# A change to a kernel

A Trainium2 kernel in raw Bass for eight cores. Each change is traced through the code before it is run; then its result is given, and at the end why.

## The inputs

From the reference program:

~~~python
D_MODEL = 1024
BATCH = 8
SEQ = 2048
DEPTH = 1
Q_BLOCK = 128
POOL_WIDTH = D_MODEL // 2
POOL_WINDOWS = (2, 4, 8, 16)
N_POOL_GROUPS = len(POOL_WINDOWS)
POOL_GROUP = POOL_WIDTH // N_POOL_GROUPS
SB_HEAD_DIM = 64
SB_HEADS = (D_MODEL // 2) // SB_HEAD_DIM
SB_WIDTH = SB_HEADS * SB_HEAD_DIM
IN_WIDTH = POOL_WIDTH + 3 * SB_WIDTH
N_BRANCHES = 2
D_FF = 4 * D_MODEL
RMS_EPS = 1e-6
def setup_inputs(seed: int = 0) -> dict:
    key = jax.random.key(seed)
    ks = jax.random.split(key, 20)
    f32 = jnp.float32
    nrm = lambda k, shape, fan_in: jax.random.normal(k, shape, f32) * (fan_in ** -0.5)
    gain = lambda k, n: 1.0 + 0.02 * jax.random.normal(k, (n,), f32)
    return {
        "x": jax.random.normal(ks[0], (BATCH, SEQ, D_MODEL), f32),
        "g_pre_mix": gain(ks[1], D_MODEL),
        "w_in": nrm(ks[2], (D_MODEL, IN_WIDTH), D_MODEL),
        "w_pool_mix": nrm(ks[3], (N_POOL_GROUPS, POOL_GROUP, POOL_GROUP), POOL_GROUP),
        "pool_scale": gain(ks[4], POOL_WIDTH),
        "w_br_pool": nrm(ks[5], (POOL_WIDTH, D_MODEL), POOL_WIDTH),
        "w_br_sb": nrm(ks[6], (SB_WIDTH, D_MODEL), SB_WIDTH),
        "w_gate": nrm(ks[7], (D_MODEL, N_BRANCHES * D_MODEL), D_MODEL),
        "b_gate": 0.01 * jax.random.normal(ks[8], (N_BRANCHES * D_MODEL,), f32),
        "w_out": nrm(ks[9], (D_MODEL, D_MODEL), D_MODEL),
        "g_post_mix": gain(ks[10], D_MODEL),
        "g_pre_mlp": gain(ks[11], D_MODEL),
        "w_up": nrm(ks[12], (D_MODEL, D_FF), D_MODEL),
        "w_down": nrm(ks[13], (D_FF, D_MODEL), D_FF),
        "g_post_mlp": gain(ks[14], D_MODEL),
    }
~~~

## The kernel

This version passes the check below. Parts that the changes do not touch are left out, as marked.

~~~python
import numpy as np
import ml_dtypes
from contextlib import ExitStack
import concourse.bass as bass
import concourse.mybir as mybir
from concourse.bass_utils import run_bass_kernel_spmd
F32 = mybir.dt.float32
BF16 = mybir.dt.bfloat16
I32 = mybir.dt.int32
AF = mybir.ActivationFunctionType
ALU = mybir.AluOpType
S = 2048
D = 1024
NT = S // 128
NP = 4
EPS = 1e-6
MAGIC = 1597463007.0
WIN = (2, 4, 8, 16)
NB = 3
UNITS = []
# ... lines 21 to 33 stand in the diff
            UNITS.append(("GA", _p, _dc, 0))
            UNITS.append(("GB", _p, _dc, 0))
        if _p == 0 and _dc in (1, 2):
            _add("PM", _dc - 1, 4)
        if _dc:
            UNITS.append(("BP", _p, _dc - 1, 0))
            UNITS.append(("BS", _p, _dc - 1, 0))
    if _p + 2 < NP:
        _add("T1", _p + 2, 4)
    for _t in range(4):
        _add("O", _p, 2, _t)
    if _p + 2 < NP:
        for _kind in "UQKV":
            _add(_kind, _p + 2, 4)
    _add("T2", _p, 4)
    if _p + 2 < NP:
        _add("PM", _p + 2, 4)
    _add("UP", _p, 32)
    for _half in range(2):
        for _pair in range(2):
            for _j in range(4):
                UNITS.append(("DN", _p, 2 * _pair, 4 * _half + _j))
                UNITS.append(("DN", _p, 2 * _pair + 1, 4 * _half + _j))
AT_U = {u: n for n, u in enumerate(UNITS)}
COST = {"T1": 1.5, "T2": 1.5, "PM": 1, "BP": 4, "BS": 4}
BANK = {}
DONE = {}
ACTS = {}
VECS = {}
# ... lines 63 to 65 left out
for _u in UNITS:
    _kind, _p, _i, _j = _u
    _first, _last = (_j % 4 == 0, _j % 4 == 3) if _kind == "DN" else (True, True)
    if _first:
        BANK[_u] = len(FREED)
        FREED.append(None)
    else:
# ... lines 73 to 79 stand in the diff
            _na += 1
            FREED[BANK[_u]] = ("a", _na)
        if _kind == "UP":
            _nr += 1
    DONE[_u], ACTS[_u], VECS[_u], RELS[_u] = _nd, _na, _nv, _nr
CHUNKS = []
CHUNK_OF = {}
def _chunk(key, units):
# ... lines 88 to 95 stand in the diff
    for _dh in range(2):
        _chunk(("o", _dh), [("O", _p, _dh, t) for t in range(4)])
    if _p + 2 < NP:
        for _c, _kind in enumerate("UQKV"):
            _chunk(("win", _c), [(_kind, _p + 2, i, 0) for i in range(4)])
    for _f in range(8):
        _chunk(("up", _f), [("UP", _p, 4 * _f + i, 0) for i in range(4)])
    for _half in range(2):
        for _j in range(4):
            _chunk(("dn", 4 * _half + _j), [("DN", _p, t, 4 * _half + _j) for t in range(4)])
# ... lines 106 to 120 stand in the diff
        for _q in range(4):
            for _c in range(_p, -1, -1):
                STEPS.append(dict(p=_p, hp=_hp, q=_q, c=_c, diag=_c == _p, c0=128 * _q if _c == _p else 0,
                                  first=_q == 0 and _c == _p, last=_q == 3 and _c == 0, grp=4 * _p + _hp))
NST = len(STEPS)
NSLOT = NST + 4
END_OF = [max(n for n, t in enumerate(STEPS) if t["p"] == p) for p in range(NP)]
# ... lines 128 to 134 stand in the diff
        done = got = 0.0
        for u in range(a, b + 1):
            done += COST.get(UNITS[u][0], 8)
            while n < last and (got + w[n - first]) / share <= done / total + 1e-9:
                got += w[n - first]
                n += 1
            out[u] = n
    for u in range(1, len(UNITS)):
        out[u] = max(out[u], out[u - 1])
    return out
SLOTS = _slots()
for _p in range(NP):
    assert SLOTS[AT_U[("BS", _p, 0, 0)] - 1] >= END_OF[_p] + 5, (_p, SLOTS[AT_U[("BS", _p, 0, 0)] - 1], END_OF[_p])
    if _p > 1:
        assert SLOTS[AT_U[("V", _p, 3, 0)]] <= END_OF[_p - 1] + 1
def build_nc():
    nc = bass.Bass("TRN2", target_bir_lowering=False)
    def dram_in(name, shape, dt=F32):
        return nc.dram_tensor(name, list(shape), dt, kind="ExternalInput").ap()
    x_d = dram_in("x", [S, D])
    w_d = {"win": dram_in("w_in", [4, 128, 4096]), "g": dram_in("w_gb", [8, 128, 3072]), "o": dram_in("w_out", [2, 128, 4096]),
           "up": dram_in("w_up", [8, 128, 4096]), "dn": dram_in("w_down", [8, 128, 4096])}
    wpm_d = dram_in("w_pool_mix", [4, 128, 128])
    gains_d = dram_in("gains", [4, 128, D])
    pscale_d = dram_in("pscale", [128, 4])
    bgate_d = dram_in("bgate", [128, 16])
    invcnt_d = dram_in("invcnt", [128, 64])
# ... lines 162 to 168 stand in the diff
            return es.enter_context(nc.sbuf_tensor(name, list(shape), dt))
        def sem(name):
            return es.enter_context(nc.semaphore(name))
        KT_ = sb("KT", [128, 8192], BF16)
        VV_ = sb("VV", [128, 8192], BF16)
        QT_ = sb("QT", [128, 4096], BF16)
        HT_ = sb("HT", [128, 8192], BF16)
        OT_ = sb("OT", [128, 4096], BF16)
        YP_ = sb("YP", [128, 4096], BF16)
        ATB = sb("ATB", [128, 16384], BF16)
        H2_ = sb("H2", [128, 4096], BF16)
        WS = sb("WS", [128, 16384], BF16)
        RR_ = sb("RR", [128, 2052], F32)
        AA_ = sb("AA", [128, 3072], BF16)
        AS_ = sb("AS", [128, 2048], BF16)
        MSK = sb("MSK", [128, 512], F32)
        GN = sb("GN", [128, 4096], F32)
        X1 = sb("X1", [128, 4096], F32)
        HB = sb("HB", [128, 2048], BF16)
        JK = sb("JK", [128, 1024], BF16)
        IDN = sb("IDN", [128, 128], BF16)
        WPM = sb("WPM", [128, 512], BF16)
        PSC = sb("PSC", [128, 4], F32)
# ... lines 192 to 198 stand in the diff
        PD = [es.enter_context(nc.psum_tensor("pd%d" % i, [128, 512], F32)) for i in range(NB)]
        KT = KT_[:].rearrange("p (c t) -> p c t", c=4)
        VV = VV_[:].rearrange("p (t e) -> p t e", t=16)
        QT = [QT_[:, i * 2048:(i + 1) * 2048].rearrange("p (c t) -> p c t", c=4) for i in range(2)]
        HT = [HT_[:, i * 4096:(i + 1) * 4096].rearrange("p (k t) -> p k t", k=8) for i in range(2)]
        OT = [OT_[:, i * 2048:(i + 1) * 2048].rearrange("p (c t) -> p c t", c=4) for i in range(2)]
        YP = [YP_[:, i * 2048:(i + 1) * 2048].rearrange("p (c t) -> p c t", c=4) for i in range(2)]
# ... lines 206 to 217 left out
        OS = [ATf[:, 2048 + t * 1024:3072 + t * 1024] for t in range(4)]
        FFS = [H2f[:, t * 512:(t + 1) * 512] for t in range(4)]
        G1, G2, G3, G4 = [GN[:, i * 1024:(i + 1) * 1024] for i in range(4)]
        def x1(t):
            return X1[:, t * 1024:(t + 1) * 1024]
# ... lines 223 to 227 left out
            return ATB[:, 2048:4096] if p == 1 else ATB[:, 0:2048]
        def upool(p, i):
            if p == 1:
                return X1[:, i * 528:(i + 1) * 528]
            return ATf[:, 6144 + i * 528:6672 + i * 528] if i < 3 else H2f[:, (i - 3) * 528:(i - 2) * 528]
        def bank(u):
# ... lines 234 to 240 stand in the diff
            base = (CHUNK_OF[u] % 4) * 4096 + b * 128
            return WS[:, base:base + n]
        s_idn, s_msk, s_icn, s_psc, s_bgt, s_wpm = sem("idn"), sem("msk"), sem("icn"), sem("psc"), sem("bgt"), sem("wpm")
        s_gain = [sem("gain%d" % i) for i in range(4)]
        s_x = [sem("xin%d" % i) for i in range(NT)]
# ... lines 246 to 263 stand in the diff
            if BANK[u] >= NB:
                kind, n = FREED[BANK[u] - NB]
                e.wait_ge(da if kind == "a" else dv, n)
        def released(e, m):
            kind, p, i, j = CHUNKS[m][1]
            if kind == "DN" and j % 4 < 3:
                e.wait_ge(dnc, 6 * p + 3 * (j // 4) + j % 4 + 1)
# ... lines 271 to 277 stand in the diff
                e.wait_ge(s_v[m % 4], 16 * (m // 4 + 1 - n))
        def tensor(e):
            def attend(n):
                if n < NST:
                    t = STEPS[n]
                    p, hp, q, c, c0 = t["p"], t["hp"], t["q"], t["c"], t["c0"]
                    if n == 0 or STEPS[n - 1]["p"] != p:
                        e.wait_ge(da, ACTS[("K", p, 3, 0)])
                    if n:
                        e.wait_ge(sc_d, 2 * n - 1)
                    for hd in range(2):
                        rows = slice(64 * hd, 64 * hd + 64)
                        i = e.matmul(PZ[(2 * n + hd) % 3][:, c0:512], QT[p % 2][rows, hp, q * 128:q * 128 + 128],
                                     KT[rows, hp, c * 512 + c0:c * 512 + 512], start=True, stop=True)
                    i.then_inc(qk_d, 1)
                m = n - 2
                if 0 <= m < NST:
                    t = STEPS[m]
# ... lines 296 to 303 left out
                if 0 <= m < NST:
                    t = STEPS[m]
                    hp, q, c, b0 = t["hp"], t["q"], t["c"], t["c0"] // 128
                    e.wait_ge(ev_d, m + 1)
                    if t["first"] and t["grp"]:
                        e.wait_ge(ot_d, t["grp"])
                    if t["first"] and t["hp"] == 0:
                        e.wait_ge(da, ACTS[("V", t["p"], 3, 0)])
                    for b in range(b0, 4):
                        for hd in range(2):
                            i = e.matmul(PO[64 * hd:64 * hd + 64, q * 128:q * 128 + 128],
                                         VV[:, 4 * c + b, (2 * hp + hd) * 64:(2 * hp + hd) * 64 + 64],
                                         AS[m % 2][:, hd, b * 128:b * 128 + 128], start=t["first"] and b == b0,
# ... lines 317 to 323 stand in the diff
                    freed(e, u)
                if u in CHUNK_OF and OPENS[CHUNK_OF[u]] == u:
                    landed(e, CHUNK_OF[u])
                if kind in ("T1", "T2"):
                    e.wait_ge(hb1 if kind == "T1" else hb6, 4 * p + a + 1)
                    for k in range(8):
                        i = e.transpose(bank(u).bitcast(BF16)[:, k * 128:(k + 1) * 128], HBS[a % 2][:, k * 128:(k + 1) * 128], IDN[:])
                elif kind in ("Q", "K", "U"):
                    e.wait_ge(da, ACTS[("T1", p, 3, 0)])
                    for k in range(8):
                        i = e.matmul(bank(u), wblk(u, 4 * k + a), HT[p % 2][:, k, :], start=k == 0, stop=k == 7)
                elif kind == "V":
# ... lines 336 to 341 stand in the diff
                    for k in range(8):
                        i = e.matmul(bank(u), wblk(u, (0 if kind == "GA" else 8) + k), HT[p % 2][:, k, :], start=k == 0, stop=k == 7)
                elif kind in ("BP", "BS"):
                    src = YP[p % 2] if kind == "BP" else OT[p % 2]
                    if a == 0 and kind == "BP":
                        e.wait_ge(da, ACTS[("PM", p, 3, 0)])
                    elif a == 0:
                        e.wait_ge(ot_d, 4 * p + 4)
                    for k in range(4):
                        i = e.matmul(bank(u), wblk(u, (16 if kind == "BP" else 20) + k), src[:, k, :], start=k == 0, stop=k == 3)
                elif kind == "O":
                    for k in range(8):
                        if a == 0 and j == 0 and k in (0, 6, 7):
                            e.wait_ge(mt_d, 8 * p + max(6, k + 1))
                        i = e.matmul(bank(u), MT[:, k, j * 128:(j + 1) * 128], wblk(u, 4 * k, 512), start=k == 0, stop=k == 7)
                elif kind == "UP":
                    if a == 0:
                        e.wait_ge(da, ACTS[("T2", p, 3, 0)])
                    for k in range(8):
                        i = e.matmul(bank(u), wblk(u, 8 * (a % 4) + k), H2[:, k, :], start=k == 0, stop=k == 7)
                else:
                    if j < 4 and a == 0:
                        e.wait_ge(dv, VECS[("UP", p, 8 * j + 7, 0)])
                    for f in range(8):
                        i = e.matmul(bank(u), AT[:, 8 * (j % 4) + f, a * 128:(a + 1) * 128], wblk(u, 4 * f, 512),
                                     start=j % 4 == 0 and f == 0, stop=j % 4 == 3 and f == 7)
                if kind != "DN" or j % 4 == 3:
                    i.then_inc(dmm, 1)
                elif a == 3:
                    i.then_inc(dnc, 1)
                for k in range(SLOTS[n - 1] if n else 0, SLOTS[n]):
                    attend(k)
        def scalar(e):
# ... lines 375 to 381 stand in the diff
            def square_x1(p, t):
# ... lines 383 to 388 stand in the diff
                    for hd in range(2):
                        z = PZ[(2 * n + hd) % 3][:, c0:512]
                        e.activation(z, z, AF.Sigmoid, scale=-1.0).then_inc(sg_d, 1)
                m = n - 2
                if 0 <= m < NST:
                    c0 = STEPS[m]["c0"]
                    e.wait_ge(tr_d, m + 1)
# ... lines 396 to 419 stand in the diff
                    dst = HT[p % 2] if kind == "T1" else H2
                    if kind == "T2" and a == 0 and p + 2 < NP:
                        e.wait_ge(plt, 4 * p + 12)
                    e.activation(dst[:, :, a * 128:(a + 1) * 128], bank(u).bitcast(BF16).rearrange("p (k t) -> p k t", k=8),
                                 AF.Copy).then_inc(da, 1)
                elif kind == "Q":
                    e.activation(QT[p % 2][:, a, :], bank(u), AF.Copy, scale=0.125).then_inc(da, 1)
                elif kind == "K":
                    e.activation(KT[:, a, p * 512:(p + 1) * 512], bank(u), AF.Copy).then_inc(da, 1)
                elif kind == "V":
                    e.activation(VV[:, 4 * p + a, :], bank(u), AF.Copy).then_inc(da, 1)
                elif kind == "U":
                    if a == 0:
                        e.wait_ge(hb1, 8 if p < 2 else 4 * p + 4)
                    e.activation(upool(p, a)[:, 0:512], bank(u), AF.Copy).then_inc(da, 1)
                elif kind == "PM":
# ... lines 436 to 449 stand in the diff
                elif kind == "UP":
                    if a >= 2:
                        e.wait_ge(dv, VECS[("UP", p, a - 2, 0)])
                    e.activation(HALF[a % 2], bank(u), AF.Relu).then_inc(rel, 1)
                elif kind == "DN" and j == 3:
                    e.activation(FFS[a], bank(u), AF.Copy).then_inc(da, 1)
                    e.wait_ge(da, ACTS[u])
                    square(("da", 4 * p + a), FFS[a], st(MSA, 4 * p + a), JK[:, 0:512])
                elif kind == "DN" and j == 7:
                    square(("db", 4 * p + a), bank(u), st(MSB, 4 * p + a), JK[:, 0:512])
                for k in range(SLOTS[n - 1] if n else 0, SLOTS[n]):
                    attend(k)
        def vector(e):
            k = 0
            def chain(i):
                nonlocal k
# ... lines 466 to 484 stand in the diff
            def norm_x1(p, t):
                if t >= 2:
# ... lines 487 to 540 stand in the diff
                        e.wait_ge(sc_d, 2 * n)
                    for hd in range(2):
                        e.wait_ge(sg_d, 2 * n + hd + 1)
                        e.tensor_tensor_scan(out=r[:, hd, c0 + 1:513], data0=PZ[(2 * n + hd) % 3][:, c0:512],
                                             data1=MSK[:, 0:512 - c0], initial=1.0 if t["diag"] else prev[:, hd, 512:513],
                                             op0=ALU.mult, op1=ALU.max if t["diag"] else ALU.bypass).then_inc(sc_d, 1)
# ... lines 547 to 562 stand in the diff
                    e.wait_ge(da, ACTS[("GA" if b == 0 else "GB", p, a, 0)])
                    if a >= 2:
                        e.wait_ge(mt_d, 8 * p + a - 1)
                    e.tensor_tensor(out=PRD[a % 2][b], in0=bank(u), in1=SIG[a % 2][b], op=ALU.mult).then_inc(dv, 1)
# ... lines 567 to 583 stand in the diff
                    e.wait_ge(dmm, DONE[u])
                    e.wait_ge(rel, RELS[u])
                    e.tensor_tensor(out=AT[:, a, :], in0=bank(u), in1=HALF[a % 2], op=ALU.mult).then_inc(dv, 1)
                elif kind == "DN" and j == 7:
# ... lines 588 to 595 stand in the diff
                                           op1=ALU.mult).then_inc(dv, 1)
                    e.scalar_tensor_tensor(out=FFS[a], in0=FFS[a], scalar=st(RD, i), in1=G4[:, 0:512], op0=ALU.mult,
                                           op1=ALU.mult).then_inc(dfa, 1)
                for m in range(SLOTS[n - 1] if n else 0, SLOTS[n]):
                    attend(m)
        def pool(e):
            def cast(m):
# ... lines 603 to 610 stand in the diff
                if n >= 2:
                    e.wait_ge(su_d, n - 1)
                if t["diag"]:
                    e.memset(RR[n % 2][:, :, t["c0"]:t["c0"] + 1], 1.0).then_inc(rc_d, 1)
                else:
                    e.tensor_copy(RR[n % 2][:, :, 0:1], RR[(n - 1) % 2][:, :, 512:513]).then_inc(rc_d, 1)
            def attend(n):
                if n < NST:
                    r, c0 = RR[n % 2], STEPS[n]["c0"]
                    e.wait_ge(sc_d, 2 * n + 2)
                    if n + 1 < NST:
                        first_column(n + 1)
                    if n >= 3:
                        e.wait_ge(tr_d, n - 2)
                    e.wait_ge(rc_d, n + 1)
# ... lines 626 to 646 stand in the diff
                    e.wait_ge(dfa, 4 * p + a + 1)
                    e.tensor_tensor(out=x1(a)[:, 0:512], in0=FFS[a], in1=x1(a)[:, 0:512], op=ALU.add).then_inc(fin, 1)
                for k in range(SLOTS[n - 1] if n else 0, SLOTS[n]):
                    attend(k)
                if u in CHUNK_OF and CHUNKS[CHUNK_OF[u]][1] == u:
# ... lines 652 to 671 stand in the diff
                p = last[1]
                if kind == "g" and i == 4 and p + 2 < NP:
                    if p == 0:
                        e.wait_ge(plt, 8)
                    else:
                        e.wait_ge(dmm, DONE[("DN", p - 1, 3, 7)])
                        e.wait_ge(fin, 8 * p)
                    for t in range(4):
                        load_x(4 * p + 8 + t)
                if kind == "g" and i == 5 and p:
                    for t in range(4):
                        e.wait_ge(fin, 8 * p - 6 + 2 * t)
                        e.dma_start(out=out_d[(4 * p - 4 + t) * 128:(4 * p - 3 + t) * 128, :], in_=x1(t)).then_inc(s_out, 16)
                if kind == "g" and i == 7:
                    if p == 0:
                        for b in range(1, 4):
                            e.dma_start(out=GN[:, b * 1024:(b + 1) * 1024], in_=gains_d[b]).then_inc(s_gain[b], 16)
                    else:
                        e.wait_ge(s_out, 64 * p)
# ... lines 691 to 707 stand in the diff
            e.wait_ge(s_out, 16 * NT)
        with nc.Block() as block:
            block.tensor(tensor)
            block.scalar(scalar)
            block.vector(vector)
# ... lines 713 to 716 left out
def _consts():
# ... lines 718 to 724 left out
    for g, w in enumerate(WIN):
# ... lines 726 to 728 left out
def _turn(a):
    return np.ascontiguousarray(a.reshape(NP, 512, D)[:, ::-1].reshape(S, D))
# ... lines 731 to 733 left out
def kernel(x, g_pre_mix, w_in, w_pool_mix, pool_scale, w_br_pool, w_br_sb, w_gate, b_gate,
# ... lines 735 to 742 left out
    gains = np.stack([np.broadcast_to(f(g)[None, :], (128, D)) for g in
                      (g_pre_mix, g_post_mix, g_pre_mlp, g_post_mlp)]).copy()
# ... lines 745 to 749 left out
    up = f(w_up).reshape(8, 128, 8, 4, 128).transpose(2, 1, 3, 0, 4).reshape(8, 128, 4096)
    down = f(w_down).reshape(4, 8, 128, 2, 512).transpose(3, 0, 2, 1, 4).reshape(8, 128, 4096)
    shared = {
        "w_in": _columns(f(w_in), 4), "w_gb": np.ascontiguousarray(w_gb), "w_out": _columns(f(w_out), 2),
        "w_up": np.ascontiguousarray(up), "w_down": np.ascontiguousarray(down), "w_pool_mix": f(w_pool_mix),
# ... lines 755 to 760 left out
~~~

## The check

Each version is built for the chip and then run in the instruction-level simulator with its race detector on. The run must end, and the outputs must be finite and agree with the reference within bounds. A version can fail by a data race, a semaphore race, a deadlock, NaN or inf, wrong values, a read of memory that it has not written, or a refusal by the build. The simulator fills memory that was never written with NaN and refuses most reads of bytes that still belong to an earlier tile.

## Change 1, to the kernel above

~~~diff
--- before.py
+++ after.py
@@ -21,13 +21,11 @@
 def _add(kind, p, n, j=0):
     for i in range(n):
         UNITS.append((kind, p, i, j))
-_add("T1", 0, 4)
-_add("Q", 0, 4)
-_add("T1", 1, 4)
-_add("Q", 1, 4)
-for _kind in "VKU":
-    _add(_kind, 0, 4)
-    _add(_kind, 1, 4)
+for _p in range(2):
+    for _kind in ("T1", "Q", "K", "V"):
+        _add(_kind, _p, 4)
+for _p in range(2):
+    _add("U", _p, 4)
 for _p in range(NP):
     for _dc in range(9):
         if _dc < 8:
@@ -73,7 +71,7 @@
         BANK[_u] = BANK[(_kind, _p, _i, _j - 1)]
     if _last:
         _nd += 1
-        if _kind in ("BP", "BS", "UP") or (_kind == "DN" and _j == 7):
+        if _kind in ("BP", "BS", "UP", "O") or (_kind == "DN" and _j == 7):
             _nv += 1
             FREED[BANK[_u]] = ("v", _nv)
         else:
@@ -88,8 +86,8 @@
     for u in units:
         CHUNK_OF[u] = len(CHUNKS)
     CHUNKS.append((key, units[-1]))
-for _c, _kind in enumerate("QVKU"):
-    _chunk(("win", (1, 3, 2, 0)[_c]), [(_kind, p, i, 0) for p in range(2) for i in range(4)])
+for _c, _kind in enumerate("QKVU"):
+    _chunk(("win", (1, 2, 3, 0)[_c]), [(_kind, p, i, 0) for p in range(2) for i in range(4)])
 for _p in range(NP):
     for _dc in range(8):
         _chunk(("g", _dc), [(k, _p, _dc, 0) for k in ("GA", "GB", "BP", "BS")])
@@ -106,15 +104,19 @@
 FIRST_USE = {}
 for _m, (_key, _u) in enumerate(CHUNKS):
     FIRST_USE.setdefault(_key, _m)
-SCRATCH = {k: i for i, k in enumerate(sorted(FIRST_USE, key=lambda k: FIRST_USE[k]))}
 OPENS = {}
 for _u in UNITS:
     if _u in CHUNK_OF:
         OPENS.setdefault(CHUNK_OF[_u], _u)
 def is_cast(m):
-    return FIRST_USE[CHUNKS[m][0]] == m
-def stores_before(m):
+    return FIRST_USE[CHUNKS[m][0]] == m and CHUNKS[m][0][0] in ("win", "g", "o")
+def casts(m):
     return sum(1 for i in range(m % 4, m + 1, 4) if is_cast(i))
+COPIES = [("win", c) for c in range(4)] + [("up", f) for f in range(8)] + [("dn", j) for j in range(8)]
+COPIES += [("g", dc) for dc in range(8)] + [("o", dh) for dh in range(2)]
+COPY_AT = [(k, p, i, 0) for k, p in (("Q", 1), ("K", 1), ("V", 1), ("U", 0), ("U", 1)) for i in (0, 2)]
+COPY_AT += [("BS", 0, 6, 0), ("BS", 0, 7, 0)] + [(k, 2, i, 0) for k in "UQKV" for i in (0, 2)]
+COPY_AT += [("UP", 0, 2 * i, 0) for i in range(10)]
 STEPS = []
 for _p in range(NP):
     for _hp in range(4):
@@ -128,7 +130,7 @@
 def _slots():
     out = [0] * len(UNITS)
     n = 0
-    for lo, hi, first, last in ((("K", 0, 3, 0), ("GB", 0, 1, 0), 0, 21), (("GA", 0, 2, 0), ("DN", 2, 3, 6), 21, NSLOT)):
+    for lo, hi, first, last in ((("V", 0, 0, 0), ("GB", 0, 1, 0), 0, 21), (("GA", 0, 2, 0), ("DN", 2, 3, 6), 21, NSLOT)):
         a, b = AT_U[lo], AT_U[hi]
         w = [0.3 + (512 - STEPS[k]["c0"]) / 512 if k < NST else 0.5 for k in range(first, last)]
         total, share = sum(COST.get(UNITS[u][0], 8) for u in range(a, b + 1)), sum(w)
@@ -162,7 +164,7 @@
     ident_d = dram_in("ident", [128, 128], BF16)
     msk_d = dram_in("msk", [128, 512])
     out_d = nc.dram_tensor("out", [S, D], F32, kind="ExternalOutput").ap()
-    wbf_d = nc.dram_tensor("wbf", [len(SCRATCH), 128, 4096], BF16).ap()
+    wbf_d = nc.dram_tensor("wbf", [len(COPIES), 128, 4096], BF16).ap()
     es = ExitStack()
     with es:
         def sb(name, shape, dt):
@@ -192,7 +194,7 @@
         BGT = sb("BGT", [128, 16], F32)
         ICN = sb("ICN", [128, 64], F32)
         UH = sb("UH", [128, 64], F32)
-        ST = sb("ST", [128, 176], F32)
+        ST = sb("ST", [128, 192], F32)
         PZ = [es.enter_context(nc.psum_tensor("pz%d" % i, [128, 512], F32)) for i in range(3)]
         PT = es.enter_context(nc.psum_tensor("pt", [128, 1024], BF16))
         PO = es.enter_context(nc.psum_tensor("po", [128, 512], F32))
@@ -234,7 +236,7 @@
             return PD[BANK[u] % NB][:]
         def st(base, i, n=1):
             return ST[:, base + i:base + i + n]
-        MS1, MSO, MSX, MSA, MSB, R1, RO, RX, RD, VA, VB, T16 = 0, 16, 32, 48, 64, 80, 96, 112, 128, 144, 148, 152
+        MS1, MSO, MSP, MSX, MSA, MSB, R1, RO, RX, RD, VA, VB, T16 = 0, 16, 32, 48, 64, 80, 96, 112, 128, 144, 160, 164, 168
         def slot(m):
             return WS[:, (m % 4) * 4096:(m % 4) * 4096 + 4096]
         def wblk(u, b, n=128):
@@ -246,18 +248,20 @@
         s_r = [sem("resid%d" % i) for i in range(4)]
         s_w = [sem("wslot%d" % i) for i in range(4)]
         s_v = [sem("wback%d" % i) for i in range(4)]
-        s_c = [sem("wcopy%d" % i) for i in range(4)]
+        s_c = [sem("wcopy%d" % i) for i in range(len(COPIES))]
         s_out = sem("out")
         dmm, da, dv, rel, dnc = sem("dense_mm"), sem("dense_act"), sem("dense_vec"), sem("relu"), sem("down_chunk")
-        sq, hb1, hb6, so, xa, mt_d, plt, vs = (sem("squares"), sem("h"), sem("h2"), sem("out_norm"), sem("x1"), sem("merged"),
-                                               sem("pooled"), sem("vec_chain"))
+        sq, hb1, hb6, xa, mt_d, plt, vs = (sem("squares"), sem("h"), sem("h2"), sem("x1"), sem("merged"), sem("pooled"),
+                                           sem("vec_chain"))
         dfa, dfb, fin = sem("down_a"), sem("down_b"), sem("final")
         qk_d, sg_d, rc_d, sc_d, su_d = sem("qk"), sem("sig"), sem("carry"), sem("scan"), sem("att")
         tr_d, ev_d, av_d, ot_d = sem("att_tr"), sem("att_ev"), sem("av"), sem("ot")
         order = [("x", i) for i in range(8)]
         for p in range(NP):
             order += [("x", 4 * p + 8 + t) for t in range(4) if p + 2 < NP]
-            order += [("o", 4 * p + t) for t in range(4)] + [("x1", 4 * p + t) for t in range(4)]
+            for t in range(4):
+                order += [("o", 4 * p + t), ("p", 4 * p + t)]
+            order += [("x1", 4 * p + t) for t in range(4)]
             order += [("da", 4 * p + t) for t in range(4)] + [("db", 4 * p + t) for t in range(4)]
         nsq = {k: i + 1 for i, k in enumerate(order)}
         def freed(e, u):
@@ -271,7 +275,7 @@
             else:
                 e.wait_ge(dmm, DONE[CHUNKS[m][1]])
         def landed(e, m):
-            n = stores_before(m)
+            n = casts(m)
             if is_cast(m):
                 e.wait_ge(s_w[m % 4], 16 * n)
             else:
@@ -317,7 +321,6 @@
                                          stop=c == 0 and b == 3, skip_group_check=True)
                     i.then_inc(av_d, 1)
             e.wait_ge(s_idn, 16)
-            e.wait_ge(s_wpm, 16)
             for n, u in enumerate(UNITS):
                 kind, p, a, j = u
                 if kind != "DN" or j % 4 == 0:
@@ -336,6 +339,8 @@
                     for k in range(8):
                         i = e.matmul(bank(u), HT[p % 2][:, k, a * 128:(a + 1) * 128], wblk(u, 4 * k, 512), start=k == 0, stop=k == 7)
                 elif kind == "PM":
+                    if p == 0 and a == 0:
+                        e.wait_ge(s_wpm, 16)
                     e.wait_ge(plt, 4 * p + a + 1)
                     i = e.matmul(bank(u), WPM[:, a * 128:(a + 1) * 128], plt_of(p)[:, a * 512:(a + 1) * 512], start=True, stop=True)
                 elif kind in ("GA", "GB"):
@@ -375,7 +380,7 @@
             def square(key, src, dst, junk):
                 if nsq[key] > 1:
                     e.wait_ge(sq, nsq[key] - 1)
-                e.activation(junk, src, AF.Square, scale=1.0 / 32, accum_out=dst).then_inc(sq, 1)
+                e.activation(junk, src, AF.Square, scale=0.5, accum_out=dst).then_inc(sq, 1)
             def square_x(i):
                 e.wait_ge(s_x[i], 16)
                 square(("x", i), xs(i), st(MS1, i), JK[:])
@@ -383,6 +388,10 @@
                 e.wait_ge(xa, 4 * p + t + 1)
                 square(("x1", 4 * p + t), x1(t), st(MSX, 4 * p + t), JK[:])
             def attend(n):
+                m = n - 4
+                if 0 <= m < NST and STEPS[m]["last"]:
+                    e.wait_ge(av_d, m + 1)
+                    e.activation(OT[STEPS[m]["p"] % 2][:, STEPS[m]["hp"], :], PO[:], AF.Copy).then_inc(ot_d, 1)
                 if n < NST:
                     c0 = STEPS[n]["c0"]
                     e.wait_ge(qk_d, n + 1)
@@ -396,24 +405,21 @@
                     if m >= 2:
                         e.wait_ge(av_d, m - 1)
                     e.activation(AS[m % 2][:, :, c0:512], PT3[:, :, c0:512], AF.Copy).then_inc(ev_d, 1)
-                m = n - 4
-                if 0 <= m < NST and STEPS[m]["last"]:
-                    e.wait_ge(av_d, m + 1)
-                    e.activation(OT[STEPS[m]["p"] % 2][:, STEPS[m]["hp"], :], PO[:], AF.Copy).then_inc(ot_d, 1)
             square_x(0)
             square_x(1)
-            e.wait_ge(s_psc, 16)
-            e.wait_ge(s_bgt, 16)
             for n, u in enumerate(UNITS):
                 kind, p, a, j = u
-                if kind == "T1" and p == 0 and a < 2:
-                    square_x(2 + a)
+                if kind == "T1" and p == 0 and a == 0:
+                    square_x(2)
+                    square_x(3)
                 if kind == "Q" and p == 0:
                     square_x(4 + a)
                 if kind == "GA" and 2 <= a < 6 and p + 2 < NP:
                     square_x(4 * p + 8 + a - 2)
-                if kind == "K" and p >= 2:
-                    square_x1(p - 2, a)
+                b = UNITS[n - 5]
+                if b[0] == "O" and b[1] < 2 and b[2] == 1 and b[3] % 2:
+                    square_x1(b[1], b[3] - 1)
+                    square_x1(b[1], b[3])
                 if kind != "DN" or j % 4 == 3:
                     e.wait_ge(dmm, DONE[u])
                 if kind in ("T1", "T2"):
@@ -436,14 +442,14 @@
                     e.activation(YP[p % 2][:, a, :], bank(u), AF.Copy, scale=PSC[:, a:a + 1]).then_inc(da, 1)
                 elif kind in ("GA", "GB"):
                     b = 0 if kind == "GA" else 1
+                    if p == 0 and a == 0 and b == 0:
+                        e.wait_ge(s_psc, 16)
+                        e.wait_ge(s_bgt, 16)
                     if a >= 2:
                         e.wait_ge(dv, VECS[("BP" if b == 0 else "BS", p, a - 2, 0)])
                     e.activation(SIG[a % 2][b], bank(u), AF.Sigmoid, bias=BGT[:, 8 * b + a:8 * b + a + 1]).then_inc(da, 1)
                 elif kind == "O":
-                    e.activation(OS[j][:, a * 512:(a + 1) * 512], bank(u), AF.Copy).then_inc(da, 1)
-                    if a == 1:
-                        e.wait_ge(da, ACTS[u])
-                        square(("o", 4 * p + j), OS[j], st(MSO, 4 * p + j), JK[:])
+                    square(("o" if a == 0 else "p", 4 * p + j), bank(u), st(MSO if a == 0 else MSP, 4 * p + j), JK[:, 0:512])
                     if a == 1 and j == 3 and p >= 2:
                         for t in range(4):
                             square_x1(p, t)
@@ -466,19 +472,26 @@
                 k += 1
                 i.then_inc(vs, 1)
                 e.wait_ge(vs, k)
-            def rsqrt(v, y, w):
+            def rsqrt(v, y, w, n):
                 chain(e.tensor_scalar(out=y.bitcast(I32), in0=v.bitcast(I32), scalar1=-0.5, scalar2=MAGIC, op0=ALU.mult, op1=ALU.add))
-                for _ in range(2):
-                    chain(e.tensor_tensor(out=w, in0=y, in1=y, op=ALU.mult))
-                    chain(e.scalar_tensor_tensor(out=w, in0=w, scalar=-0.5, in1=v, op0=ALU.mult, op1=ALU.mult))
-                    chain(e.scalar_tensor_tensor(out=y, in0=w, scalar=1.5, in1=y, op0=ALU.add, op1=ALU.mult))
-            def rstd(ms, out, i, n):
-                chain(e.tensor_scalar(out=st(VA, 0, n), in0=st(ms, i, n), scalar1=EPS, scalar2=None, op0=ALU.add))
-                rsqrt(st(VA, 0, n), st(out, i, n), st(VB, 0, n))
+                for c in (-3.0, -12.0):
+                    if n == 1:
+                        chain(e.tensor_scalar(out=w, in0=y, scalar1=y, scalar2=v, op0=ALU.mult, op1=ALU.mult))
+                    else:
+                        chain(e.tensor_tensor(out=w, in0=y, in1=y, op=ALU.mult))
+                        chain(e.tensor_tensor(out=w, in0=w, in1=v, op=ALU.mult))
+                    chain(e.scalar_tensor_tensor(out=y, in0=w, scalar=c, in1=y, op0=ALU.add, op1=ALU.mult))
+            def rstd(out, i, n, ms, more=None):
+                if more is None:
+                    chain(e.tensor_scalar(out=st(VA, 0, n), in0=st(ms, i, n), scalar1=256 * EPS, scalar2=None, op0=ALU.add))
+                else:
+                    chain(e.scalar_tensor_tensor(out=st(VA, 0, n), in0=st(ms, i, n), scalar=256 * EPS, in1=st(more, i, n),
+                                                 op0=ALU.add, op1=ALU.add))
+                rsqrt(st(VA, 0, n), st(out, i, n), st(VB, 0, n), n)
             def norm_x(i, stats):
                 e.wait_ge(sq, nsq[("x", i + stats - 1 if stats else i)])
                 if stats:
-                    rstd(MS1, R1, i, stats)
+                    rstd(R1, i, stats, MS1)
                 if i % 4 >= 2 or i in (4, 5):
                     e.wait_ge(dmm, DONE[("T1", (i - 2) // 4, (i - 2) % 4, 0)])
                 e.scalar_tensor_tensor(out=HBS[i % 2], in0=xs(i), scalar=st(R1, i), in1=G1, op0=ALU.mult, op1=ALU.mult).then_inc(hb1, 1)
@@ -487,54 +500,54 @@
                     e.wait_ge(dmm, DONE[("T2", p, t - 2, 0)])
                 e.scalar_tensor_tensor(out=HBS[t % 2], in0=x1(t), scalar=st(RX, 4 * p + t), in1=G3, op0=ALU.mult,
                                        op1=ALU.mult).then_inc(hb6, 1)
-            def norm_out(p):
-                e.wait_ge(sq, nsq[("o", 4 * p + 3)])
-                rstd(MSO, RO, 4 * p, 4)
-                for t in range(4):
-                    e.scalar_tensor_tensor(out=OS[t], in0=OS[t], scalar=st(RO, 4 * p + t), in1=G2, op0=ALU.mult,
-                                           op1=ALU.mult).then_inc(so, 1)
-            def begin_x1(p):
-                e.wait_ge(sq, nsq[("x1", 4 * p + 3)])
-                rstd(MSX, RX, 4 * p, 4)
-                norm_x1(p, 0)
-                norm_x1(p, 1)
-            def pooling(p, g):
-                e.wait_ge(da, ACTS[("U", p, g, 0)])
-                if p == 0 and g == 0:
-                    e.wait_ge(hb1, 8)
-                    e.wait_ge(s_icn, 16)
+            def rstd_out(p, t):
+                e.wait_ge(sq, nsq[("p", 4 * p + t + 1)])
+                rstd(RO, 4 * p + t, 2, MSO, MSP)
+            def add_out(p, t):
+                e.wait_ge(s_r[t], 16 * (p + 1))
+                e.wait_ge(dv, VECS[("O", p, 1, t)])
+                e.scalar_tensor_tensor(out=x1(t), in0=OS[t], scalar=st(RO, 4 * p + t), in1=x1(t), op0=ALU.mult, op1=ALU.add).then_inc(xa, 1)
+            def rstd_x1(p, t):
+                e.wait_ge(sq, nsq[("x1", 4 * p + t + 1)])
+                rstd(RX, 4 * p + t, 2, MSX)
+            def pooling(p, g, part):
                 u, sa, sb_ = upool(p, g), upool(p, 4), upool(p, 5)
                 out = plt_of(p)[:, g * 512:(g + 1) * 512]
-                if p == 0:
-                    chain(e.memset(u[:, 512:528], 0.0))
+                cv = sb_ if g in (1, 3) else sa
+                if part == 0:
+                    e.wait_ge(da, ACTS[("U", p, g, 0)])
+                    if p == 0 and g == 0:
+                        e.wait_ge(hb1, 8)
+                        e.wait_ge(s_icn, 16)
+                    if p == 0:
+                        chain(e.memset(u[:, 512:528], 0.0))
+                    else:
+                        chain(e.tensor_copy(u[:, 512:528], UH[:, g * 16:(g + 1) * 16]))
+                    if p < NP - 1:
+                        chain(e.tensor_copy(UH[:, g * 16:(g + 1) * 16], u[:, 0:16]))
+                    chain(e.tensor_tensor(out=sa[:, 0:527], in0=u[:, 0:527], in1=u[:, 1:528], op=ALU.add))
+                elif part == 1:
+                    if g >= 1:
+                        chain(e.tensor_tensor(out=sb_[:, 0:525], in0=sa[:, 0:525], in1=sa[:, 2:527], op=ALU.add))
+                    if g >= 2:
+                        chain(e.tensor_tensor(out=sa[:, 0:521], in0=sb_[:, 0:521], in1=sb_[:, 4:525], op=ALU.add))
                 else:
-                    chain(e.tensor_copy(u[:, 512:528], UH[:, g * 16:(g + 1) * 16]))
-                if p < NP - 1:
-                    chain(e.tensor_copy(UH[:, g * 16:(g + 1) * 16], u[:, 0:16]))
-                chain(e.tensor_tensor(out=sa[:, 0:527], in0=u[:, 0:527], in1=u[:, 1:528], op=ALU.add))
-                cv = sa
-                if g >= 1:
-                    chain(e.tensor_tensor(out=sb_[:, 0:525], in0=sa[:, 0:525], in1=sa[:, 2:527], op=ALU.add))
-                    cv = sb_
-                if g >= 2:
-                    chain(e.tensor_tensor(out=sa[:, 0:521], in0=sb_[:, 0:521], in1=sb_[:, 4:525], op=ALU.add))
-                    cv = sa
-                if g >= 3:
-                    chain(e.tensor_tensor(out=sb_[:, 0:513], in0=sa[:, 0:513], in1=sa[:, 8:521], op=ALU.add))
-                    cv = sb_
-                if p:
-                    e.scalar_tensor_tensor(out=out, in0=cv[:, 0:512], scalar=1.0 / WIN[g], in1=u[:, 0:512], op0=ALU.mult,
-                                           op1=ALU.subtract).then_inc(plt, 1)
-                else:
-                    chain(e.scalar_tensor_tensor(out=out, in0=cv[:, 0:512], scalar=1.0 / WIN[g], in1=u[:, 0:512], op0=ALU.mult,
-                                                 op1=ALU.subtract))
-                    chain(e.tensor_tensor(out=st(T16, 0, 16), in0=cv[:, 496:512], in1=ICN[:, g * 16:(g + 1) * 16], op=ALU.mult))
-                    e.tensor_tensor(out=out[:, 496:512], in0=st(T16, 0, 16), in1=u[:, 496:512], op=ALU.subtract).then_inc(plt, 1)
-                e.wait_ge(plt, 4 * p + g + 1)
+                    if g >= 3:
+                        chain(e.tensor_tensor(out=sb_[:, 0:513], in0=sa[:, 0:513], in1=sa[:, 8:521], op=ALU.add))
+                    i = e.scalar_tensor_tensor(out=out, in0=cv[:, 0:512], scalar=1.0 / WIN[g], in1=u[:, 0:512], op0=ALU.mult,
+                                               op1=ALU.subtract)
+                    if p == 0:
+                        chain(i)
+                        chain(e.tensor_tensor(out=st(T16, 0, 16), in0=cv[:, 496:512], in1=ICN[:, g * 16:(g + 1) * 16], op=ALU.mult))
+                        i = e.tensor_tensor(out=out[:, 496:512], in0=st(T16, 0, 16), in1=u[:, 496:512], op=ALU.subtract)
+                    i.then_inc(plt, 1)
+                    e.wait_ge(plt, 4 * p + g + 1)
             def attend(n):
                 if n < NST:
                     t = STEPS[n]
                     c0, r, prev = t["c0"], RR[n % 2], RR[(n - 1) % 2]
+                    if n == 0:
+                        e.wait_ge(s_msk, 16)
                     if n >= 2:
                         e.wait_ge(su_d, n - 1)
                     if n:
@@ -547,16 +560,28 @@
             e.wait_ge(s_gain[0], 16)
             norm_x(0, 1)
             norm_x(1, 1)
-            e.wait_ge(s_msk, 16)
             for n, u in enumerate(UNITS):
                 kind, p, a, j = u
                 if kind == "T1" and a < 2:
-                    norm_x(4 * p + 2 + a, 1 if p < 2 else 0)
-                if kind == "Q" and p == 0 and a < 2:
-                    norm_x(4 + a, 1)
-                back = UNITS[n - 4]
-                if back[0] == "U":
-                    pooling(back[1], back[2])
+                    norm_x(4 * p + 2 + a, 2 if p == 0 and a == 0 else 0)
+                if kind == "Q" and p == 0 and a == 3:
+                    norm_x(4, 4)
+                    norm_x(5, 0)
+                for part in range(3):
+                    b = UNITS[n - 4 - part]
+                    if b[0] == "U":
+                        pooling(b[1], b[2], part)
+                for k, b in ((1, UNITS[n - 1]), (2, UNITS[n - 2]), (3, UNITS[n - 3]), (7, UNITS[n - 7]), (8, UNITS[n - 8])):
+                    if b[0] == "O" and b[1] < 2 and b[2] == 1 and b[3] % 2:
+                        if k == 1:
+                            rstd_out(b[1], b[3] - 1)
+                        elif k in (2, 3):
+                            add_out(b[1], b[3] - 3 + k)
+                        elif k == 7:
+                            rstd_x1(b[1], b[3] - 1)
+                        elif b[3] == 1:
+                            norm_x1(b[1], 0)
+                            norm_x1(b[1], 1)
                 if kind in ("BP", "BS"):
                     b = 0 if kind == "BP" else 1
                     e.wait_ge(dmm, DONE[u])
@@ -567,17 +592,23 @@
                     if b and a == 7 and p + 2 < NP:
                         norm_x(4 * p + 8, 4)
                         norm_x(4 * p + 9, 0)
-                elif kind == "O" and a == 1 and j == 3 and p >= 2:
-                    if p == 2:
+                elif kind == "O":
+                    if p == 0 and j == 0 and a == 0:
                         e.wait_ge(s_gain[1], 16)
-                    norm_out(p)
-                    begin_x1(p)
-                elif kind == "U" and p >= 2 and a == 2:
-                    e.wait_ge(s_gain[1], 16)
-                    norm_out(p - 2)
-                elif kind == "V" and p >= 2 and a == 0:
-                    e.wait_ge(s_gain[2], 16)
-                    begin_x1(p - 2)
+                        e.wait_ge(s_gain[2], 16)
+                    e.wait_ge(dmm, DONE[u])
+                    e.wait_ge(sq, nsq[("o" if a == 0 else "p", 4 * p + j)])
+                    e.tensor_tensor(out=OS[j][:, a * 512:(a + 1) * 512], in0=bank(u), in1=G2[:, a * 512:(a + 1) * 512],
+                                    op=ALU.mult).then_inc(dv, 1)
+                    if p >= 2 and a == 1 and j % 2:
+                        rstd_out(p, j - 1)
+                        add_out(p, j - 1)
+                        add_out(p, j)
+                    if p >= 2 and a == 1 and j == 3:
+                        rstd_x1(p, 0)
+                        norm_x1(p, 0)
+                        norm_x1(p, 1)
+                        rstd_x1(p, 2)
                 elif kind == "T2" and a < 2:
                     norm_x1(p, 2 + a)
                 elif kind == "UP":
@@ -588,8 +619,7 @@
                     i = 4 * p + a
                     e.wait_ge(s_gain[3], 16)
                     e.wait_ge(sq, nsq[("db", i)])
-                    chain(e.scalar_tensor_tensor(out=st(VA, 0), in0=st(MSA, i), scalar=EPS, in1=st(MSB, i), op0=ALU.add, op1=ALU.add))
-                    rsqrt(st(VA, 0), st(RD, i), st(VB, 0))
+                    rstd(RD, i, 1, MSA, MSB)
                     if a >= 2:
                         e.wait_ge(fin, 2 * i - 2)
                     e.scalar_tensor_tensor(out=HALF[a % 2], in0=bank(u), scalar=st(RD, i), in1=G4[:, 512:1024], op0=ALU.mult,
@@ -603,8 +633,6 @@
                 kind, i = CHUNKS[m][0]
                 if m >= 4:
                     released(e, m - 4)
-                    if is_cast(m - 4):
-                        e.wait_ge(s_c[m % 4], 16 * stores_before(m - 4))
                 e.dma_start(out=slot(m)[:, 0:3072] if kind == "g" else slot(m), in_=w_d[kind][i]).then_inc(s_w[m % 4], 16)
             def first_column(n):
                 t = STEPS[n]
@@ -626,21 +654,16 @@
                     e.tensor_tensor(out=AA[n % 3][:, :, c0:512], in0=r[:, :, c0:512], in1=r[:, :, c0 + 1:513],
                                     op=ALU.subtract).then_inc(su_d, 1)
             for m in range(4):
+                if m:
+                    e.wait_ge(s_x[2 * m + 1], 16)
                 cast(m)
-                if m == 1:
-                    e.dma_start(out=WPM[:].rearrange("p (g d) -> p g d", g=4), in_=wpm_d.rearrange("g p d -> p g d")).then_inc(s_wpm, 16)
+            e.dma_start(out=WPM[:].rearrange("p (g d) -> p g d", g=4), in_=wpm_d.rearrange("g p d -> p g d")).then_inc(s_wpm, 16)
             first_column(0)
             for n, u in enumerate(UNITS):
                 kind, p, a, j = u
                 if kind == "BS":
                     e.wait_ge(dv, VECS[u])
                     e.tensor_tensor(out=MT[:, a, :], in0=PRD[a % 2][0], in1=PRD[a % 2][1], op=ALU.add).then_inc(mt_d, 1)
-                elif (kind == "U" and p >= 2 and a == 3) or (kind == "O" and p >= 2 and a == 1 and j == 3):
-                    q = p - 2 if kind == "U" else p
-                    for t in range(4):
-                        e.wait_ge(s_r[t], 16 * (q + 1))
-                        e.wait_ge(so, 4 * q + t + 1)
-                        e.tensor_tensor(out=x1(t), in0=OS[t], in1=x1(t), op=ALU.add).then_inc(xa, 1)
                 elif kind == "DN" and j == 7:
                     e.wait_ge(dv, VECS[u])
                     e.tensor_tensor(out=x1(a)[:, 512:1024], in0=HALF[a % 2], in1=x1(a)[:, 512:1024], op=ALU.add).then_inc(fin, 1)
@@ -652,20 +675,23 @@
                     m = CHUNK_OF[u] + 4
                     if m < len(CHUNKS) and is_cast(m):
                         cast(m)
+                if u in COPY_AT:
+                    c = COPY_AT.index(u)
+                    (kind, i), n3 = COPIES[c], 3072 if COPIES[c][0] == "g" else 4096
+                    e.dma_start(out=wbf_d[c][:, 0:n3], in_=w_d[kind][i]).then_inc(s_c[c], 16)
         def sync(e):
             def load_x(i):
                 e.dma_start(out=xs(i), in_=x_d[i * 128:(i + 1) * 128, :]).then_inc(s_x[i], 16)
-            load_x(0)
-            e.dma_start(out=GN[:, 0:1024], in_=gains_d[0]).then_inc(s_gain[0], 16)
             e.dma_start(out=IDN[:], in_=ident_d).then_inc(s_idn, 16)
-            load_x(1)
-            load_x(2)
-            load_x(3)
-            e.dma_start(out=PSC[:], in_=pscale_d).then_inc(s_psc, 16)
-            e.dma_start(out=BGT[:], in_=bgate_d).then_inc(s_bgt, 16)
-            e.dma_start(out=MSK[:], in_=msk_d).then_inc(s_msk, 16)
+            for i in range(4):
+                load_x(i)
+                if i == 0:
+                    e.dma_start(out=GN[:, 0:1024], in_=gains_d[0]).then_inc(s_gain[0], 16)
+                    e.dma_start(out=PSC[:], in_=pscale_d).then_inc(s_psc, 16)
+                    e.dma_start(out=BGT[:], in_=bgate_d).then_inc(s_bgt, 16)
             for i in range(4, 8):
                 load_x(i)
+            e.dma_start(out=MSK[:], in_=msk_d).then_inc(s_msk, 16)
             e.dma_start(out=ICN[:], in_=invcnt_d).then_inc(s_icn, 16)
             for m in range(len(CHUNKS)):
                 (kind, i), last = CHUNKS[m]
@@ -691,17 +717,11 @@
                     for t in range(4):
                         e.dma_start(out=x1(t), in_=x_d[(4 * p + t) * 128:(4 * p + t + 1) * 128, :]).then_inc(s_r[t], 16)
                 n = 3072 if kind == "g" else 4096
-                copy = wbf_d[SCRATCH[(kind, i)]][:, 0:n]
-                if is_cast(m):
-                    landed(e, m)
-                    e.dma_start(out=copy, in_=slot(m)[:, 0:n]).then_inc(s_c[m % 4], 16)
-                else:
-                    f = FIRST_USE[(kind, i)]
+                if not is_cast(m):
+                    c = COPIES.index((kind, i))
                     released(e, m - 4)
-                    e.wait_ge(s_c[f % 4], 16 * stores_before(f))
-                    if is_cast(m - 4):
-                        e.wait_ge(s_c[m % 4], 16 * stores_before(m - 4))
-                    e.dma_start(out=slot(m)[:, 0:n], in_=copy).then_inc(s_v[m % 4], 16)
+                    e.wait_ge(s_c[c], 16)
+                    e.dma_start(out=slot(m)[:, 0:n], in_=wbf_d[c][:, 0:n]).then_inc(s_v[m % 4], 16)
             for t in range(4):
                 e.wait_ge(fin, 26 + 2 * t)
                 e.dma_start(out=out_d[(12 + t) * 128:(13 + t) * 128, :], in_=x1(t)).then_inc(s_out, 16)
~~~

### Trace

1. Hunks in order.
 - Unit order becomes T1, Q, K, V for p=0, then p=1, then U0, U1.
 - O banks are freed by `dv`.
 - The win chunks are reordered.
 - `is_cast` is limited to win/g/o; new `COPIES` and `COPY_AT`; first slot window moves to V(0,0).
 - ST goes from 176 to 192 columns; `s_c` becomes one per copy; `so` goes.
 - Square order gains "p"; squares use scale 0.5.
 - PE: the WPM wait moves.
 - ACT: the OT copy moves earlier, waits move, and O becomes a square of the bank.
 - DVE: new rsqrt/rstd, `add_out`, three-part pooling, O multiplies by G2.
 - Pool: copies added, x1 add removed. Sync: load order, simpler weight reads.

2. Chunk keys. `(1, 2, 3, 0)` with "QKVU" gives Q=1, K=2, V=3, U=0, the same as "UQKV" enumerated later. Consistent.

3. Copies: 4+8+8+8+2 = 30. `COPY_AT`: 10+2+8+10 = 30. up 0..7 sit at V(1,0), V(1,2), U(0,0), U(0,2), U(1,0), U(1,2), BS6, BS7; dn at the p=2 U..V units; g and o at UP(0,0..18). Does any read come before its copy is issued? up is first needed at UP(0), g and o again at p=1. Sync waits `s_c[c]` for 16, one increment each. Pool reassigns `kind` and `i` only at the end of an iteration. The cast DMA is issued from GpSimd, which the Trainium skill's DMA page requires. Slots are no longer stored from, so dropping the `s_c` wait in `cast` leaves only `released`, which is present.

4. Slot window. Cost from V(0,0) to GB(0,1) is 32+6+96+64+32 = 230; step weights sum to 14.8+5.75 = 20.55. After V(0,3) (32/230 = 0.139) two steps are issued (2.35/20.55 = 0.114; the third needs 0.153). Step 0's AV waits for V(0,3), already issued, so no deadlock. Step 16 needs 16.1/20.55 = 0.783, about cost 180, past K(1,3) and V(1,3). The first assert needs 20 and gets 21.

5. ST layout: VA=160..163, VB=164..167, T16=168..183, inside 192. The rsqrt algebra: (w-3)y = -2y1; then w = 4v·y1², and (w-12)(-2y1) = 16·y2. Squares at 0.25 over 1024 give 256·ms, so 16·rsqrt(256·ms) is right, with 256·EPS matching. The `n == 1` pointer scalars are both fp32, so they have the same dtype, as the Trainium skill's VectorE page requires.

6. Squares. Does ACT issue them in `order`? x2, x3 at T1(0,0), x4..7 at Q0; then o,p per t; `square_x1` for p<2 comes at O offsets 3+5=8 and 7+5=12, after the last O. Matches. Negative indices for small n reach DN units, so nothing fires.

7. O bank. ACT squares it and DVE multiplies from it. DVE waits `sq` for that same square first, so the two never touch the bank together, and PE waits `dv`. `VECS` and `dv` both count one per O. `add_out` waits `s_r[t]` and its own O product. Sync loads X1 for p=0 after `plt` 8, which ends `upool(1)`'s use of X1. For p=0, `add_out` sits at offsets 5, 6, 9, 10; `rstd_x1` at 10 and 14; ACT's matching `xa` waits at 8 and 12. No cycle. The aliases of MT, SIG and `xs` are left out and not judged.

8. OT copy moved ahead: ACT in attend(n) waits `av_d` n-3, which depends on an `ev_d` that ACT emitted earlier. This frees PO sooner.

9. Pooling. Formerly one call did a whole group. Now:
 `for part in range(3): b = UNITS[n - 4 - part]` and `pooling(b[1], b[2], part)`.
 Scratch is `sa, sb_ = upool(p, 4), upool(p, 5)`, which depends on p and not on g. Does the staggering keep one group's `sa` alive until its last part? U units of one p are adjacent. With U(0,0) at index i:
 - n=i+4: part 0 of g0 writes `sa` = pair sums of u0.
 - n=i+5: part 0 of g1 writes `sa` = pair sums of u1; part 1 of g0 does nothing.
 - n=i+6: part 0 of g2 writes `sa` from u2; part 1 of g1 then computes `sb_` from that `sa`; part 2 of g0 computes `out` from `cv = sa`, u2's sums, minus u0.
 - n=i+7: part 0 of g3 overwrites `sa`; part 1 of g2 builds `sb_` and then `sa` from u3's sums; part 2 of g1 reads `sb_`, now u3's window of 4.
 - n=i+8: part 1 of g3 reads `sa[:, 0:525]`, whose first 521 columns are already a window-8 sum, and rewrites `sb_` and `sa`; part 2 of g2 reads that `sa`.
 - n=i+9: part 2 of g3 uses `sa`, summed too many times.

10. Does anything restore the right sums, or turn this into another failure? Every operation goes through `chain`, which waits `vs` before the next, so all accesses are ordered on one engine: no race. Columns read were written: `sa` to 527, `sb_` to 525, before any read. `plt` still counts 4p+g+1 in order. So the numbers are finite and belong to the wrong channels and windows. It recurs at p=1, 2 and 3, since all four use adjacent U units.

11. Size of the effect. Group 0's output becomes half the pair sum of group 2's u minus its own u: unrelated values of the same scale. It passes through PM, BP, the gate and the output norm, which rescales the branch to unit size before the residual add, so it is not washed out.

12. Weighing: copies, banks, semaphores and the norm algebra close on the printed lines. The shared `sa`/`sb_` across staggered groups fails on every schedule, in program order, without any race. The expected failure is finite outputs outside the bounds.

Verdict before the run: it gives wrong values (chance of passing: 4 in 100).

### Result

The version failed with a data race.

~~~text
RaceCondition: Single-core race (core 0)
READ(ST) without proper synchronization with prior op WRITE(ST) which is DVE instruction #25, but this READ is only synchronized with DVE instructions through #24.
Prior Instruction I-9955 : DVE TensorScalarPtr out=[dt.float32@ST_set+160:[[192, 128], [1, 4]]] in=[dt.float32@ST_set+4:[[192, 128], [1, 4]], 0.000256] op0=AluOpType.add reverse0=False op1=AluOpType.bypass reverse1=False apply_transpose=False is_tensor_scalar_addr=False is_scalar_tensor_tensor=False is_tensor_tensor_scan=False negate_second_output=False  update:S[vec_chain]++1
Current Instruction I-9957 : DVE TensorScalarPtr out=[dt.int32@ST_set+100:[[192, 128], [1, 4]]] in=[dt.int32@ST_set+160:[[192, 128], [1, 4]], -0.5, 1597463007] op0=AluOpType.mult reverse0=False op1=AluOpType.add reverse1=False apply_transpose=False is_tensor_scalar_addr=False is_scalar_tensor_tensor=False is_tensor_tensor_scan=False negate_second_output=False  update:S[vec_chain]++1
~~~

## Trying a fix

DVE instruction #25 adds 0.000256 into ST columns 160 to 163 for `norm_x(4, 4)`; I-9957 reads them, synchronized only through #24. `chain` counts in `vector`'s `k`, but the new `for k, b in (...)` runs in that same function and leaves `k` at 8 each time it ends. The chained operations before #25 are 6, 6 and 8, so `vec_chain` is already 20; #25 raises it to 21, while `chain` waits for 9, which passes at once. The loop needs its own name, which also restores every later chain. Separately, step 9's fault stands: staggered groups overwrite shared `sa` and `sb_`. Finishing all three parts at offset 4 cures it; more scratch would need space in left-out aliases, and longer offsets could miss the `plt` waits.

~~~diff
--- before.py
+++ after.py
@@ -568,15 +568,15 @@
                     norm_x(4, 4)
                     norm_x(5, 0)
-                for part in range(3):
-                    b = UNITS[n - 4 - part]
-                    if b[0] == "U":
+                b = UNITS[n - 4]
+                if b[0] == "U":
+                    for part in range(3):
                         pooling(b[1], b[2], part)
-                for k, b in ((1, UNITS[n - 1]), (2, UNITS[n - 2]), (3, UNITS[n - 3]), (7, UNITS[n - 7]), (8, UNITS[n - 8])):
+                for lag, b in ((1, UNITS[n - 1]), (2, UNITS[n - 2]), (3, UNITS[n - 3]), (7, UNITS[n - 7]), (8, UNITS[n - 8])):
                     if b[0] == "O" and b[1] < 2 and b[2] == 1 and b[3] % 2:
-                        if k == 1:
+                        if lag == 1:
                             rstd_out(b[1], b[3] - 1)
-                        elif k in (2, 3):
-                            add_out(b[1], b[3] - 3 + k)
-                        elif k == 7:
+                        elif lag in (2, 3):
+                            add_out(b[1], b[3] - 3 + lag)
+                        elif lag == 7:
                             rstd_x1(b[1], b[3] - 1)
                         elif b[3] == 1:
~~~

With `k` touched by `chain` alone, each wait again equals the increments issued, so #25 is complete before its reader. Each group now finishes with `sa` and `sb_` before the next begins, in the old order and at the old offset, and `plt` still counts in order; PM(0,0) follows U(1,3) by five units, so no wait gains a cycle. The remaining risk is a fault behind this early race, in the left-out aliases or the new copies; it looks modest. Chance of passing: 82 in 100.

The patched version passed the check.

The run confirms the two hunks together; neither was tested alone, and no run shows the wrong values of step 9 by themselves. The patched version was not run on a chip. It cures both faults and adds no wait. What it gives up is the spreading of one group's pooling over three units: all three parts run in one unit again, as before the change.

## Why change 1 failed

A chained wait orders a chained operation before its reader only if the count it asks for takes in that operation's own increment. `vs` only grows, so a wait for a smaller count can pass while the operation still runs; here 20 increments had already landed, and the wait for 9 ordered nothing. In Python a `for` target is an assignment in its function, and `nonlocal k` makes `chain` share that very name. Before the change no printed loop in `vector` rebound `k`; its slot loop uses `m`.

The second rule concerns scratch. `sa` and `sb_` are chosen by p alone, so a group has to finish with them before the next group writes them. One call for a whole group ensured that before the change. Correct chained waits would not help, because the overwriting stands in program order.

A chip would likely be harmed by the race too (not run): the Trainium skill's VectorE page says the DRAIN does not make a same-engine read after write safe, and reports stale reads of small statistics.

The trace in hindsight. Step 10 went wrong: "Every operation goes through `chain`, which waits `vs` before the next". It took for granted that `chain` still waited for its own increment. No step visited the new name `k` in `for k, b in (...)`, although `nonlocal k` stands in the same function. Following `k` through one trip would have shown it: 20 after unit T1(0,0)'s `norm_x(2, 2)`, 8 after the loop, and 9 at the next `chain`. The choice of `m` in `for m in range(SLOTS[n - 1] if n else 0, SLOTS[n])`, where the other engines write `k`, was a hint.

Step 12's claim that the semaphores close on the printed lines and its "without any race" fall with it, and the verdict named the wrong kind of failure. Step 9 holds on recount, but its fault lies later, in the pooling; the race at Q(0,3) stopped the run first.

To carry over. When a change adds a loop or variable to a function whose closure counts semaphore increments through `nonlocal`, check that the new name does not rebind the counter, and run the count across one loop trip.
